# A change to a kernel

A Trainium2 kernel in Tile. Each change is traced through the code before it is run; then its result is given, and at the end why.

## The inputs

From the reference program:

~~~python
D_MODEL = 1024
BATCH = 1
SEQ = 512
DEPTH = 2
CHUNK = 64
N_MIXERS = 2
GLA_HEADS = 4
GLA_DK = D_MODEL // 2
GLA_DV = D_MODEL
GLA_DK_HEAD = GLA_DK // GLA_HEADS
GLA_DV_HEAD = GLA_DV // GLA_HEADS
GLA_GATE_RANK = 16
GLA_GATE_TAU = 16.0
GLA_IN_WIDTH = 2 * GLA_DK + 2 * GLA_DV + GLA_GATE_RANK
ATT_HEADS = 16
ATT_HEAD_DIM = D_MODEL // ATT_HEADS
LEFT_CHUNKS = 8
BAND = (LEFT_CHUNKS + 1) * CHUNK
MAX_REL = 128
N_REL = 2 * MAX_REL + 1
D_FF = 4 * D_MODEL
DEEPNORM_ALPHA = (2.0 * DEPTH) ** 0.25
DEEPNORM_BETA = (8.0 * DEPTH) ** -0.25
LN_EPS = 1e-5
RMS_EPS = 1e-6
NEG_INF = -1e30
N_GLA_LAYERS = (DEPTH + 1) // 2
N_ATT_LAYERS = DEPTH // 2
kernel_name = "hybrid_gla_chunkattn_deepnorm_adaln"
_drawn_inputs = setup_inputs
def setup_inputs(seed: int = 0) -> dict:
    key = jax.random.key(seed)
    ks = jax.random.split(key, 16)
    nrm = lambda k, shape, s: jax.random.normal(k, shape, jnp.float32) * s
    D = D_MODEL
    return {
        "x": nrm(ks[0], (BATCH, SEQ, D), 1.0),
        "c": nrm(ks[1], (BATCH, D), 1.0),
        "w_ada": nrm(ks[2], (DEPTH, D, 6 * D), 0.1 * D ** -0.5),
        "b_ada": nrm(ks[3], (DEPTH, 6 * D), 0.02),
        "ln_g": 1.0 + nrm(ks[4], (DEPTH, 2, D), 0.02),
        "ln_b": nrm(ks[5], (DEPTH, 2, D), 0.02),
        "gla_w_in": nrm(ks[6], (N_GLA_LAYERS, D, GLA_IN_WIDTH), D ** -0.5),
        "gla_w_gk2": nrm(ks[7], (N_GLA_LAYERS, GLA_GATE_RANK, GLA_DK), GLA_GATE_RANK ** -0.5),
        "gla_b_gk": nrm(ks[8], (N_GLA_LAYERS, GLA_DK), 0.1),
        "gla_g_norm": 1.0 + nrm(ks[9], (N_GLA_LAYERS, GLA_HEADS, GLA_DV_HEAD), 0.02),
        "gla_w_out": nrm(ks[10], (N_GLA_LAYERS, GLA_DV, D), DEEPNORM_BETA * GLA_DV ** -0.5),
        "att_w_in": nrm(ks[11], (N_ATT_LAYERS, D, 3 * D), D ** -0.5),
        "att_b_in": nrm(ks[12], (N_ATT_LAYERS, 3 * D), 0.02),
        "att_rel_bias": nrm(ks[13], (N_ATT_LAYERS, ATT_HEADS, N_REL), 0.2),
        "att_w_out": nrm(ks[14], (N_ATT_LAYERS, D, D), DEEPNORM_BETA * D ** -0.5),
        "ff_w1": nrm(jax.random.fold_in(ks[15], 0), (DEPTH, D, D_FF), D ** -0.5),
        "ff_w2": nrm(jax.random.fold_in(ks[15], 1), (DEPTH, D_FF, D), DEEPNORM_BETA * D_FF ** -0.5),
    }
def setup_inputs(seed=0):
    import zlib
    import numpy as np
    out = dict(_drawn_inputs(seed))
    spreads = {}
    factors = {'gla_b_gk': 6.713, 'gla_g_norm': 8.0, 'att_b_in': 7.867, 'att_rel_bias': 7.52}
    for name, (base, spread) in spreads.items():
        noise = np.random.default_rng([zlib.crc32(name.encode()), seed]).standard_normal(out[name].shape)
        drawn = base * np.exp(spread * noise) if base else spread * noise
        out[name] = __import__('jax').numpy.asarray(drawn.astype(out[name].dtype))
    for name, factor in factors.items():
        out[name] = (out[name] * factor).astype(out[name].dtype)
    return out
~~~

## The kernel

This version passes the check below. Parts that the changes do not touch are left out, as marked.

~~~python
from contextlib import ExitStack
import concourse.bass as bass
import concourse.tile as tile
import concourse.bass_isa as bass_isa
from concourse import mybir
from concourse.masks import make_identity
from concourse._compat import with_exitstack
F32 = mybir.dt.float32
F32R = mybir.dt.float32r
U32 = mybir.dt.uint32
AF = mybir.ActivationFunctionType
ALU = mybir.AluOpType
AX = mybir.AxisListType
P = 128
D = 1024
S = 512
KT = D // P
HT = S // 2
ALPHA = 4.0 ** 0.25
LN_EPS = 1e-5
RMS_EPS = 1e-6
NEG = -1e30
TAU = 16.0
C_ADA = 0
C_LNG = 96
C_LNB = 128
C_BGK = 160
C_GN = 164
C_BQ = 172
C_BK = 180
N_COL = 188
SH1, SC1, G1, SH2, SC2, G2 = range(6)
class InOrder:
    def __init__(self, tc, eng):
        self.tc, self.eng, self.prev = tc, eng, None
    def __getattr__(self, name):
        f = getattr(self.eng, name)
        def g(*a, **k):
            r = f(*a, **k)
            i = getattr(r, "ins", None)
            if i is not None:
                if self.prev is not None:
                    self.tc.add_manual_dep(i, self.prev.name,
                                           mybir.DependencyInfo(mybir.DependencyClass.NoSync, mybir.DependencyReason.DATA),
                                           reason="order")
                self.prev = i
            return r
        return g
@with_exitstack
def trunk(ctx, tc, xT, c, ada, cols, gk1, gk2, w_qk, w_v, w_g, w_go, a_qk, a_v, a_bv, a_tab,
          a_win, a_o, f1, f2, out):
    nc = tc.nc
    V, A, G, T = (InOrder(tc, e) for e in (nc.vector, nc.scalar, nc.gpsimd, nc.tensor))
    const = ctx.enter_context(tc.tile_pool(name="const", bufs=1))
    xpool = ctx.enter_context(tc.tile_pool(name="xpool", bufs=1))
    act = ctx.enter_context(tc.tile_pool(name="act", bufs=26))
    rawp = ctx.enter_context(tc.tile_pool(name="rawp", bufs=5))
    wp = ctx.enter_context(tc.tile_pool(name="wp", bufs=4))
    psp = ctx.enter_context(tc.tile_pool(name="psp", bufs=8, space=bass.MemoryType.PSUM))
    uid = [0]
    def nm(s):
        uid[0] += 1
        return f"{s}{uid[0]}"
    def bank():
        return psp.tile([P, S], F32, tag="ps", name=nm("ps"))
    def act_r():
        return act.tile([P, 2, S], F32R, tag="act", name=nm("ar"))
    def act_f():
        return act.tile([P, 2, S], F32, tag="act", name=nm("af"))
    def tt(eng, o, a, b, op):
        eng.tensor_tensor(out=o, in0=a, in1=b, op=op)
    def stt(o, a, s, b, op0, op1):
        V.scalar_tensor_tensor(out=o, in0=a, scalar=s, in1=b, op0=op0, op1=op1)
    def lo_of(eng, o, x, hi):
        return eng.tensor_tensor(out=o, in0=x, in1=hi.bitcast(F32), op=ALU.subtract)
    def mm3(ps, lhs, rhs, start, stop):
        T.matmul(ps, lhs[0], rhs[0], start=start, stop=False)
        T.matmul(ps, lhs[0], rhs[1], start=False, stop=False)
        T.matmul(ps, lhs[1], rhs[0], start=False, stop=stop)
    def tab_ln():
        A.preload_act_table_set("natural_log_exp_and_others")
    col = const.tile([P, N_COL], F32, name="col")
    csil = act.tile([P, D], F32, tag="act", name="csil")
    nc.sync.dma_start(out=csil, in_=c.to_broadcast([P, D]))
    A.activation(out=csil, in_=csil, func=AF.Silu)
    tab_ln()
    xs = [xpool.tile([P, S], F32, name=f"x{k}") for k in range(KT)]
    mods = const.tile([P, 2, 48], F32, name="mods")
    bq8 = const.tile([P, 8], F32, name="bq8")
    eps_rms = const.tile([P, 1], F32, name="eps_rms")
    ident = const.tile([P, P], F32, name="ident")
    ones_c = const.tile([P, P], F32, name="ones_c")
    ones_h = const.tile([P, P], F32, name="ones_h")
    def ada_unit(l, t, k):
        raw = rawp.tile([P, D], F32, tag="raw", name=nm("raw"))
        nc.sync.dma_start(out=raw, in_=ada[l, t * 8 + k])
        if (l, t, k) == (0, SH1, 0):
            nc.sync.dma_start(out=col, in_=cols)
            for ll in range(2):
                for ty in (SC1, G1, SC2, G2):
                    b = C_ADA + ll * 48 + ty * 8
                    G.tensor_scalar(out=col[:, b:b + 8], in0=col[:, b:b + 8], scalar1=1.0, scalar2=None, op0=ALU.add)
            G.tensor_scalar(out=bq8, in0=col[:, C_BQ:C_BQ + 8], scalar1=0.125, scalar2=None, op0=ALU.mult)
        if t == SC1 and l == 0:
            nc.sync.dma_start(out=xs[k], in_=xT[k * P:(k + 1) * P, :])
        i = t * 8 + k
        V.scalar_tensor_tensor(out=raw, in0=raw, scalar=1.0, in1=csil, op0=ALU.mult, op1=ALU.mult,
                               accum_out=mods[:, l, i:i + 1])
        tt(V, mods[:, l, i:i + 1], mods[:, l, i:i + 1], col[:, C_ADA + l * 48 + i:C_ADA + l * 48 + i + 1], ALU.add)
    def mod(l, t, k):
        return mods[:, l, t * 8 + k:t * 8 + k + 1]
    plan = []
    state = {"pos": 0, "look": 0}
    ready_w, ready_f = [], []
    def emit_unit():
        kind, what = plan[state["pos"]]
        state["pos"] += 1
        if kind == "a":
            ada_unit(*what)
            return
        raw = rawp.tile([P, D], F32, tag="raw", name=nm("raw"))
        nc.sync.dma_start(out=raw, in_=what)
        if kind in "ef":
            hi = act.tile([P, D], F32R, tag="act", name=nm("fhi"))
            lo = act.tile([P, D], F32R, tag="act", name=nm("flo"))
        else:
            hi = wp.tile([P, D], F32R, tag="whi", name=nm("whi"))
            lo = wp.tile([P, D], F32R, tag="wlo", name=nm("wlo"))
        if kind == "s":
            for q in range(2):
                A.copy(out=hi[:, q * S:(q + 1) * S], in_=raw[:, q * S:(q + 1) * S])
        else:
            A.copy(out=hi, in_=raw)
        lo_of(G if kind in "ps" else V, lo, raw, hi)
        (ready_f if kind == "f" else ready_w).append((hi, lo))
    def fill(n=None):
        n = state["look"] if n is None else n
        while len(ready_w) < n and state["pos"] < len(plan):
            emit_unit()
    later = []
    def next_w(f=True):
        for _ in range(2):
            if later:
                later.pop(0)()
        fill(1)
        r = ready_w.pop(0)
        if f:
            fill()
        return r
    def add_units(units, adas=(), per=1, kind="w"):
        adas = list(adas)
        for u in units:
            plan.append((kind, u))
            for _ in range(per):
                if adas:
                    plan.append(("a", adas.pop(0)))
        for a in adas:
            plan.append(("a", a))
    def add_out(units, fgs, adas=(), early=False, pool=0):
        adas = list(adas)
        for i, u in enumerate(units):
            if fgs and early and i > 3:
                plan.append(("f", fgs[i - 4]))
            plan.append(("e" if early and i < 4 else "p" if i < pool else "w", u))
            if fgs and not early and 1 < i < 6:
                plan.append(("f", fgs[i - 2]))
            if adas and i < 4:
                plan.append(("a", adas.pop(0)))
        for a in adas:
            plan.append(("a", a))
    def ada_list(l, *ts):
        return [(l, t, k) for t in ts for k in range(8)]
    for k in range(KT):
        plan.append(("a", (0, SH1, k)))
        plan.append(("a", (0, SC1, k)))
        plan.append(("s", w_qk[k]))
    add_units([w_v[k] for k in range(8)], ada_list(0, G1))
    add_units([w_g[k] for k in range(8)], ada_list(0, SC2, SH2), 2, kind="p")
    fg1 = lambda l: [f1[l, m] for m in range(4)]
    add_out([w_go[k] for k in range(8)], fg1(0), pool=2)
    def add_mlp(l, fgs, ad):
        ad = list(ad)
        for m in range(4, 8):
            plan.append(("w", f1[l, m]))
            plan.extend(("a", x) for x in ad[m - 4:m - 3])
        rest = [u for g in range(3) for u in [f2[l, g * 8 + m] for m in range(8)] + [f1[l, g * 8 + 8 + m] for m in range(8)]]
        add_units(rest, ad[4:])
        add_out([f2[l, 24 + m] for m in range(8)], fgs)
    add_mlp(0, [a_qk[0], a_qk[8], a_qk[1], a_qk[9]], ada_list(0, G2) + ada_list(1, SH1, SC1, G1, SC2, SH2, G2))
    add_units([a_v[k] for k in range(8)])
    for p in range(2, 8):
        add_units([a_qk[p], a_qk[8 + p]])
    add_out([a_o[k] for k in range(8)], fg1(1), early=True)
    add_mlp(1, [], [])
    def wk(w, k, n=P):
        return w[0][:, k * n:(k + 1) * n], w[1][:, k * n:(k + 1) * n]
    def uk(u, k, lo=0, hi=S):
        return u[k][:, 0, lo:hi], u[k][:, 1, lo:hi]
    def mtile(u, f=True):
        w = next_w(f)
        ps = bank()
        for k in range(KT):
            mm3(ps, wk(w, k), uk(u, k), k == 0, k == KT - 1)
        return ps
    def ln_cols(l, i, nxt):
# ... lines 206 to 209 left out
        if nxt is not None:
# ... lines 211 to 213 left out
            a1 = const.tile([P, 8], F32, name=nm("a1"))
            b1 = const.tile([P, 8], F32, name=nm("b1"))
            tt(G, a1, g, mS, ALU.mult)
            tt(G, b1, b, mS, ALU.mult)
            tt(G, b1, b1, mH, ALU.add)
            ag = const.tile([P, 8], F32, name=nm("ag"))
            ab = const.tile([P, 8], F32, name=nm("ab"))
            G.tensor_scalar(out=ag, in0=g, scalar1=ALPHA, scalar2=None, op0=ALU.mult)
            G.tensor_scalar(out=ab, in0=b, scalar1=ALPHA, scalar2=None, op0=ALU.mult)
            r.update(a=a1, b1=b1, ag=ag, ab=ab)
        return r
    cur = {}
    def boundary(src, l, gt, open_lnt, mk_cols, fg_evac, events=None, final=False):
        lnc = mk_cols()
        acc = act_f()
        accz, accq = acc[:, 0, :], acc[:, 1, :]
        shs = act_f()
        shift = shs[:, 0, :]
        nsq = [0]
        def sq_of(x, n):
            q = shs[:, 1, 0:n]
            if n < S:
                nsq[0] += 1
                q = shs[:, 1, (nsq[0] % 2) * HT:(nsq[0] % 2 + 1) * HT]
            A.activation(out=q, in_=x, func=AF.Square)
            return q
        pss, wts, left = {}, {}, {}
        def part(m, ks):
            if m not in pss:
                wts[m] = next_w(False)
                pss[m] = bank()
                left[m] = KT
            for k in ks:
                mm3(pss[m], wk(wts[m], k), uk(src, k), left[m] == KT, left[m] == 1)
                left[m] -= 1
        def ev(m):
            stt(xs[m], pss[m], mod(l, gt, m), xs[m], ALU.mult, ALU.add)
            if m == 1:
                tt(V, accz, xs[0], xs[1], ALU.add)
        def shift_mm():
            pm = bank()
            T.matmul(pm, ones_h, accz, start=True, stop=True)
            A.copy(out=shift, in_=pm)
            for j in (4, 5, 6, 7):
                tt(G, xs[j], xs[j], shift, ALU.subtract)
            for j in (0, 1):
                tt(V, xs[j], xs[j], shift, ALU.subtract)
        for e in (events or [(0, range(8)), (1, range(8)), (2, range(8)), "shift", (3, range(8))]):
            if e == "shift":
                shift_mm()
                continue
            if callable(e):
                e()
                continue
            part(*e)
            m = e[0]
            if left[m] == 0:
                ev(m)
                if m < 3:
                    fill(3)
        lnt = open_lnt()
        fill(4)
        ws = [next_w(False) for _ in range(4)]
        for m in (2, 3):
            tt(V, xs[m], xs[m], shift, ALU.subtract)
        tt(V, accz, xs[0], xs[1], ALU.add)
        A.activation(out=accq, in_=xs[0], func=AF.Square)
        tt(G, accq, accq, sq_of(xs[1], S), ALU.add)
        for m in (2, 3):
            tt(V, accz, accz, xs[m], ALU.add)
            tt(G, accq, accq, sq_of(xs[m], S), ALU.add)
        def half_mm(m, hf, ps, j):
            o = ps[:, j * HT:(j + 1) * HT]
            for k in range(KT):
                mm3(o, wk(ws[m - 4], k), uk(src, k, hf * HT, (hf + 1) * HT), k == 0, k == KT - 1)
        def half_ev(m, hf, ps, j):
            hs = slice(hf * HT, (hf + 1) * HT)
            xh = xs[m][:, hs]
            stt(xh, ps[:, j * HT:(j + 1) * HT], mod(l, gt, m), xh, ALU.mult, ALU.add)
            q = sq_of(xh, HT)
            tt(V, accz[:, hs], accz[:, hs], xh, ALU.add)
            tt(V if m == 7 or (final and hf and m > 5) else G, accq[:, hs], accq[:, hs], q, ALU.add)
        st = {}
        def tl(tag, bufs=2):
            return lnt.tile([P, HT], F32, tag=tag, bufs=bufs, name=nm(tag))
        def stats1(hf):
            hs = slice(hf * HT, (hf + 1) * HT)
            ps = bank()
            dm = ps[:, 0:HT]
            qm = ps[:, HT:S]
            T.matmul(dm, ones_c, accz[:, hs], start=True, stop=True)
            T.matmul(qm, ones_c, accq[:, hs], start=True, stop=True)
            d2 = tl("d2")
            A.activation(out=d2, in_=dm, func=AF.Square)
            mn = tl("mn", 1)
            A.copy(out=mn, in_=dm)
            tt(V, xs[0][:, hs], xs[0][:, hs], dm, ALU.subtract)
            ve = tl("ve", 1)
            stt(ve, qm, LN_EPS, d2, ALU.add, ALU.subtract)
            for k in (1, 3, 5, 7):
                tt(G, xs[k][:, hs], xs[k][:, hs], mn, ALU.subtract)
            ln = tl("d2")
            A.activation(out=ln, in_=ve, func=AF.Ln)
            y0 = tl("y0", 1)
            A.activation(out=y0, in_=ln, func=AF.Exp, scale=-0.5)
            for k in (2, 4):
                tt(V, xs[k][:, hs], xs[k][:, hs], dm, ALU.subtract)
            st[hf] = dm, ve, y0
        def stats2(hf):
            hs = slice(hf * HT, (hf + 1) * HT)
            dm, ve, y0 = st[hf]
            t = tl("d2")
            tt(V, t, y0, y0, ALU.mult)
            tt(V, xs[6][:, hs], xs[6][:, hs], dm, ALU.subtract)
            stt(t, t, -0.5, ve, ALU.mult, ALU.mult)
            y = tl("y")
            stt(y, t, 1.5, y0, ALU.add, ALU.mult)
            st[hf] = y
            for k in (1, 3, 5, 7):
                tt(G, xs[k][:, hs], xs[k][:, hs], y, ALU.mult)
        un = None if final else [act_r() for _ in range(KT)]
        us = {}
        def ap1(hf, p):
            ks = (2 * p, 2 * p + 1)
            hs = slice(hf * HT, (hf + 1) * HT)
            k = ks[0]
            tt(V, xs[k][:, hs], xs[k][:, hs], st[hf], ALU.mult)
            for k in ks:
                xh = xs[k][:, hs]
                a1, b1 = lnc["a"][:, k:k + 1], lnc["b1"][:, k:k + 1]
                us[k] = tl("u", 4)
                A.activation(out=un[k][:, 0, hs], in_=xh, func=AF.Identity, scale=a1, bias=b1)
                if k % 2:
                    V.tensor_scalar(out=us[k], in0=xh, scalar1=a1, scalar2=b1, op0=ALU.mult, op1=ALU.add)
                else:
                    A.activation(out=us[k], in_=xh, func=AF.Identity, scale=a1, bias=b1)
        def ap2(hf, p):
            hs = slice(hf * HT, (hf + 1) * HT)
            for k in (2 * p, 2 * p + 1):
                lo_of(V, un[k][:, 1, hs], us[k], un[k][:, 0, hs])
        def out_tile(hf, k, dve):
            hs = slice(hf * HT, (hf + 1) * HT)
            g, b = lnc["g"][:, k:k + 1], lnc["b"][:, k:k + 1]
            if k % 2 == 0:
                tt(V, xs[k][:, hs], xs[k][:, hs], st[hf], ALU.mult)
            o = tl("u", 4)
            if dve:
                V.tensor_scalar(out=o, in0=xs[k][:, hs], scalar1=g, scalar2=b, op0=ALU.mult, op1=ALU.add)
            else:
                A.activation(out=o, in_=xs[k][:, hs], func=AF.Identity, scale=g, bias=b)
            nc.sync.dma_start(out=out[k * P:(k + 1) * P, hs], in_=o)
        pa = {}
        for m in range(4, 8):
            pa[m] = bank()
            half_mm(m, 0, pa[m], 0)
            half_ev(m, 0, pa[m], 0)
        pb = {m: bank() for m in range(4, 8)}
        half_mm(4, 1, pb[4], 0)
        stats1(0)
        stats2(0)
        half_ev(4, 1, pb[4], 0)
        half_mm(5, 1, pb[5], 0)
        if final:
            order = (0, 1, 2, 4, 3, 6, 5, 7)
            for m in (5, 6, 7):
                if m > 5:
# ... lines 380 to 399 left out
        half_ev(7, 1, pb[7], 0)
        fw = [ready_f.pop(0) for _ in range(4)]
        def fg(hf, pf, ks):
            for k in ks:
                for i in range(4):
                    mm3(pf[i // 2][:, (i % 2) * HT:(i % 2 + 1) * HT], wk(fw[i], k), uk(un, k, hf * HT, (hf + 1) * HT),
                        k == 0 and i % 2 == 0, k == KT - 1 and i % 2 == 1)
        fa = [bank(), bank()]
        fg(0, fa, (0, 1))
# ... lines 409 to 421 left out
        for hf, pf in ((0, fa), (1, fb)):
            fill(1 + hf)
            rest = None
            for i in range(4):
                nxt = fg_evac(i, pf[i // 2][:, (i % 2) * HT:(i % 2 + 1) * HT], hf * HT, (hf + 1) * HT, True)
                if rest:
                    rest()
                rest = nxt
            rest()
        for k in range(KT):
            later.append(lambda k=k: A.activation(out=xs[k], in_=xs[k], func=AF.Identity, scale=lnc["ag"][:, k:k + 1],
                                                  bias=lnc["ab"][:, k:k + 1]))
        return un
    def gla():
        es = ExitStack()
        gc = es.enter_context(tc.tile_pool(name="gc", bufs=1))
        gt = es.enter_context(tc.tile_pool(name="gt", bufs=2))
        gk2_sb = gc.tile([48, S], F32, name="gk2_sb")
        gk_raw = gc.tile([P, KT, 16], F32, name="gk_raw")
        gk_sb = gc.tile([48, S], F32, name="gk_sb")
        rmask = gc.tile([P, S], F32, name="rmask")
        sel = gc.tile([P, S], F32, name="sel")
        at = [gc.tile([P, S], F32, name=f"at{i}") for i in range(2)]
        u = [act_r() for _ in range(KT)]
        pss = [bank() for _ in range(8)]
        for k in range(KT):
            w = next_w()
            A.activation(out=u[k][:, 0, :], in_=xs[k], func=AF.Identity, scale=mod(0, SC1, k), bias=mod(0, SH1, k))
            uf = gt.tile([P, S], F32, tag="t1", name=nm("uf"))
            V.tensor_scalar(out=uf, in0=xs[k], scalar1=mod(0, SC1, k), scalar2=mod(0, SH1, k), op0=ALU.mult, op1=ALU.add)
            lo_of(V, u[k][:, 1, :], uf, u[k][:, 0, :])
            for m in range(8):
# ... lines 454 to 458 left out
            if k == 1:
# ... lines 460 to 463 left out
                gk_t = wp.tile([P, D], F32R, tag="whi", name="gk_w")
# ... lines 465 to 491 left out
        A.copy(out=gk_sb, in_=pg[0:48, :])
# ... lines 493 to 497 left out
        def prep(h):
# ... lines 499 to 501 left out
            e = gt.tile([P, S], F32, tag="t1", name=nm("e"))
            A.activation(out=e, in_=pz, func=AF.Abs, bias=bcol)
            L = gt.tile([P, S], F32, tag="t2", name=nm("L"))
# ... lines 505 to 508 left out
            cum = gt.tile([P, 4, P], F32, tag="t3", name=nm("cum"))
            cumf = cum.rearrange("p b t -> p (b t)")
            V.tensor_tensor_scan(out=cumf, data0=rmask, data1=L, initial=0.0, op0=ALU.mult, op1=ALU.add)
            M = gt.tile([P, 4, P], F32, tag="t2", name=nm("M"))
            Mf = M.rearrange("p b t -> p (b t)")
            tt(V, M, cum, cum[:, :, 63:64].to_broadcast([P, 4, P]), ALU.subtract)
            dd = gc.tile([P, 3], F32, name=nm("dec"))
            tt(V, dd, M[:, 0:3, 127:128].rearrange("p a b -> p (a b)"),
               cum[:, 1:4, 63:64].rearrange("p a b -> p (a b)"), ALU.add)
            e1 = gt.tile([P, S], F32, tag="t1", name=nm("e1"))
            e2 = gt.tile([P, S], F32, tag="t3", name=nm("e2"))
# ... lines 520 to 530 left out
        def s1(h):
# ... lines 532 to 547 left out
            kt = gt.tile([P, 3 * P], F32, tag="kt", bufs=2, name=nm("kt"))
# ... lines 549 to 568 left out
        def s3a(h):
# ... lines 570 to 572 left out
            for d in range(2):
# ... lines 574 to 580 left out
                s = gt.tile([P, S], F32, tag="t1", name=nm("s"))
# ... lines 582 to 584 left out
            sqa = gt.tile([P, S], F32, tag="t3", name=nm("sqa"))
            tt(V, sqa, sq[0], sq[1], ALU.add)
            sqs[h] = sqa
        def s3b(h):
            ofs[h] = act_f()
            for d in range(2):
                c0 = C_GN + h * 2 + d
                stt(ofs[h][:, d, :], pos_[h][d], col[:, c0:c0 + 1], ys[h], ALU.mult, ALU.mult)
        o, ys, ofs = [], {}, {}
        def s4a(h):
            pm = bank()
            T.matmul(pm, ones_h, sqs[h], start=True, stop=True)
            y0 = gt.tile([P, S], F32, tag="y0", name=nm("y0"))
            A.activation(out=y0, in_=pm, func=AF.Ln, bias=eps_rms)
            A.activation(out=y0, in_=y0, func=AF.Exp, scale=-0.5)
            ve = gt.tile([P, S], F32, tag="t2", name=nm("ve"))
            V.tensor_scalar(out=ve, in0=pm, scalar1=RMS_EPS, scalar2=None, op0=ALU.add)
            t = gt.tile([P, S], F32, tag="t1", name=nm("t"))
            tt(V, t, y0, y0, ALU.mult)
            stt(t, t, -0.5, ve, ALU.mult, ALU.mult)
            stt(y0, t, 1.5, y0, ALU.add, ALU.mult)
            ys[h] = y0
        def s4b(h):
            rr = [act_r(), act_r()]
            for d in range(2):
                tt(V, sgs[h][:, d, :], sgs[h][:, d, :], ofs[h][:, d, :], ALU.mult)
                A.copy(out=rr[d][:, 0, :], in_=sgs[h][:, d, :])
            for d in range(2):
                lo_of(V, rr[d][:, 1, :], sgs[h][:, d, :], rr[d][:, 0, :])
            o.extend(rr)
        gps = {}
        def gmm(m):
            if m % 2 == 0:
                sgs[m // 2] = act_f()
            gps[m] = mtile(u, m < 6)
        def silu(m):
            A.activation(out=sgs[m // 2][:, m % 2, :], in_=gps[m], func=AF.Silu)
        def vpass(n, hooks):
            pv = [bank() for _ in range(4)]
# ... lines 624 to 630 left out
            for i in range(4):
                if i % 2:
                    V.tensor_copy(v[i][:, n, :], pv[i])
                else:
                    A.copy(out=v[i][:, n, :], in_=pv[i])
        nop = lambda: None
        vpass(0, [lambda: prep(0), lambda: prep(1), nop, nop])
        vpass(1, [lambda: prep(2), lambda: prep(3), lambda: s1(0), lambda: s1(1)])
        seq = {0: [lambda: silu(0), lambda: s2(0)],
               1: [lambda: silu(1), lambda: s3a(0), lambda: s2(1)],
               2: [lambda: silu(2), lambda: s1(2), lambda: s3a(1)],
               3: [lambda: silu(3), lambda: s2(2), lambda: s1(3), tab_ln, lambda: s4a(0), lambda: s4a(1), lambda: s3b(0), lambda: s3b(1)],
               4: [lambda: silu(4), lambda: s2(3), lambda: s3a(2), lambda: s4b(0)],
               5: [lambda: silu(5), lambda: s3a(3), lambda: s4b(1)],
               6: [tab_ln, lambda: s4a(2), lambda: s3b(2), lambda: s4a(3), lambda: fill(3), lambda: s4b(2), lambda: s3b(3), lambda: silu(6)],
               7: [lambda: silu(7), lambda: s4b(3), tab_ln]}
        for m in range(8):
            gmm(m)
            for f in seq[m]:
                f()
        ev = [(0, range(4)), (1, range(4)), (0, (4, 5)), (1, (4, 5)), (0, (6, 7)), (1, (6, 7)), (2, range(8)), (3, range(4)), "shift", (3, range(4, 8))]
        return o, ev, es
    qs, ks = [None] * 8, [None] * 8
    def hi_lo(t, f, h0, h1):
        A.copy(out=t[:, 0, h0:h1], in_=f[:, h0:h1])
        lo_of(V, t[:, 1, h0:h1], f[:, h0:h1], t[:, 0, h0:h1])
    def evac_qk(p, is_k, ps, h0, h1, split=False):
        lst = ks if is_k else qs
        if lst[p] is None:
            lst[p] = act_r()
        t = lst[p]
        f = cur["tmp"].tile([P, S], F32, tag="h32", bufs=2, name=nm("f"))
        if is_k:
            b, sc = col[:, C_BK + p:C_BK + p + 1], 1.0
        else:
            b, sc = bq8[:, p:p + 1], 0.125
        A.activation(out=f[:, h0:h1], in_=ps, func=AF.Identity, scale=sc, bias=b)
        if split:
            return lambda: hi_lo(t, f, h0, h1)
        hi_lo(t, f, h0, h1)
    def att(u):
        es = ExitStack()
        ac = es.enter_context(tc.tile_pool(name="ac", bufs=1))
        ab_ = es.enter_context(tc.tile_pool(name="ab", bufs=2))
        cur["tmp"] = ab_
        vt = [ac.tile([P, 8, 192], F32, name=f"vt{i}") for i in range(4)]
        for i in range(4):
            G.memset(vt[i][:, :, 64:128], 1.0)
        tab_c = ac.tile([P, 16], F32, name="tab_c")
        nc.sync.dma_start(out=tab_c, in_=a_tab.to_broadcast([P, 16]))
        ng = ac.tile([P, 16], F32, name="ng")
        G.tensor_scalar(out=ng, in0=tab_c, scalar1=-1.0, scalar2=None, op0=ALU.mult)
        sab = {}
        def s_pre(h):
            sA, sB = act_f(), act_f()
            b = sB[:, 0, 256:S]
            nc.sync.dma_start(out=b, in_=a_win[h])
            G.memset(b[64:128, 0:64], NEG)
            sab[h] = sA, sB, b
        W = [S, 384, 256, P]
        st, mbs, sps = {}, {}, {}
        def s_mm(h):
            p, r0 = h // 2, (h % 2) * 64
            rows = slice(r0, r0 + 64)
            q, k = qs[p], ks[p]
            pss = [bank()[:, 0:S], bank()[:, 0:384]]
            pl = bank()
            pss += [pl[:, 0:256], pl[:, 256:S]]
            for j in range(4):
                ps = pss[j]
                n = max(W[j], 256)
                mm3(ps[:, 0:n], (k[rows, 0, j * P:(j + 1) * P], k[rows, 1, j * P:(j + 1) * P]),
                    (q[rows, 0, S - n:S], q[rows, 1, S - n:S]), True, True)
            sps[h] = pss
        def s_a(h):
            sA, sB, b = sab[h]
            sAf = sA.rearrange("p a b -> p (a b)")
            s = [sAf[:, 0:S], sAf[:, S:S + 384], sB[:, 0, 0:256], sAf[:, S + 384:2 * S]]
            for j in range(4):
                ps = sps[h][j]
                off = max(W[j], 256) - W[j]
                nb = min(W[j], 256)
                stt(s[j][:, 0:nb], ps[:, off:off + nb], ng[:, h:h + 1], b[:, 0:nb], ALU.add, ALU.add)
                if W[j] > 256:
                    A.copy(out=s[j][:, 256:W[j]], in_=ps[:, 256:W[j]])
            mx = sB[:, 1, :]
            V.tensor_copy(mx[:, 0:P], s[0][:, 0:P])
            tt(V, mx[:, P:S], s[0][:, P:S], s[1], ALU.max)
            tt(V, mx[:, 256:S], mx[:, 256:S], s[2], ALU.max)
            tt(V, mx[:, 384:S], mx[:, 384:S], s[3], ALU.max)
            mb = ab_.tile([P, S], F32, tag="mb", name=nm("mb"))
            G.partition_all_reduce(mb, mx, P, bass_isa.ReduceOp.max)
            tt(G, s[0], s[0], mb, ALU.subtract)
            st[h] = (s, sAf)
            mbs[h] = mb
        def s_b(h):
            s_b1(h)
            s_b2(h)
        def s_b1(h):
            s, sAf = st[h]
            mb = mbs[h]
            tt(V, s[1], s[1], mb[:, P:S], ALU.subtract)
            tt(V, s[2], s[2], mb[:, 256:S], ALU.subtract)
            tt(V, s[3], s[3], mb[:, 384:S], ALU.subtract)
        def s_b2(h):
            s, sAf = st[h]
            A.activation(out=sAf, in_=sAf, func=AF.Exp)
            A.activation(out=s[2], in_=s[2], func=AF.Exp)
        def pv(h):
            p = h // 2
            c0 = (h % 2) * 64
            ps = bank()
            s = st[h][0]
            for j in range(4):
                T.matmul(ps[:, j * P:S], vt[j][:, p, c0:c0 + P], s[j], start=(j == 0), stop=(j == 3))
            return ps
        o = []
        fin = {}
        def fin1(p, pa, pb):
            s = ab_.tile([P, S], F32, tag="h32", name=nm("s"))
            A.copy(out=s[0:64, :], in_=pa[64:128, :])
            A.copy(out=s[64:128, :], in_=pb[0:64, :])
            y = ab_.tile([P, S], F32, tag="mb", name=nm("y"))
            A.activation(out=y, in_=s, func=AF.Ln)
            A.activation(out=y, in_=y, func=AF.Exp, scale=-1.0)
            fin[p] = s, y, pa, pb
        def fin2(p):
            s, y, pa, pb = fin[p]
            tt(V, s, s, y, ALU.mult)
            V.tensor_scalar(out=s, in0=s, scalar1=-1.0, scalar2=2.0, op0=ALU.mult, op1=ALU.add)
            tt(V, y, y, s, ALU.mult)
            tt(V, s[0:64, :], pa[0:64, :], y[0:64, :], ALU.mult)
            tt(V, s[64:128, :], pb[64:128, :], y[64:128, :], ALU.mult)
        def fin3(p):
            s = fin[p][0]
            r = act_r()
            A.copy(out=r[:, 0, :], in_=s)
            lo_of(V, r[:, 1, :], s, r[:, 0, :])
            o.append(r)
        def finish(p, pa, pb):
            fin1(p, pa, pb)
            fin2(p)
            fin3(p)
        bv = act_f()
        nc.sync.dma_start(out=bv.rearrange("p a b -> p (a b)"), in_=a_bv.to_broadcast([P, D]))
        def vpass(n, hooks):
# ... lines 777 to 784 left out
            for i in range(4):
                ov = vt[i][:, n * 4:(n + 1) * 4, :].rearrange("p a (b c) -> p a b c", c=64)[:, :, 0:3:2, :]
                tt(V, ov, pvb[i].rearrange("p (a b c) -> p a b c", b=2, c=64),
                   bv[:, n, :].rearrange("p (a b c) -> p a b c", b=2, c=64), ALU.add)
        def both(*fs):
            def f():
                for x in fs:
                    x()
            return f
        nop = lambda: None
        s_pre(0)
        s_pre(1)
        vpass(0, [nop, nop, lambda: s_mm(0), lambda: s_a(0)])
        vpass(1, [lambda: s_mm(1), both(lambda: s_b(0), lambda: s_a(1)), nop, nop])
        prev = None
        for p in range(6):
            pq = mtile(u, False)
            s_pre(2 * p + 2)
            s_pre(2 * p + 3)
            if prev:
                fin1(*prev)
                fin2(p - 1)
            s_b1(2 * p + 1)
            s_mm(2 * p + 2)
            evac_qk(p + 2, 0, pq, 0, S)
            if prev:
                fin3(p - 1)
            s_a(2 * p + 2)
            s_b2(2 * p + 1)
            if p < 5:
                fill(2)
            pk = mtile(u, False)
            s_mm(2 * p + 3)
            evac_qk(p + 2, 1, pk, 0, S)
            s_a(2 * p + 3)
            s_b1(2 * p + 2)
            s_b2(2 * p + 2)
            fill(2)
            prev = (p, pv(2 * p), pv(2 * p + 1))
        s_pre(14)
        s_pre(15)
        hold = {}
        def e_pv(h):
            def f():
                hold[h] = pv(h)
            return f
        def t1():
            s_mm(14)
            fin1(*prev)
            fin2(5)
            s_b1(13)
            s_a(14)
            fin3(5)
            s_b2(13)
            fill(3)
        def t2():
            s_mm(15)
            s_b1(14)
            s_a(15)
            s_b2(14)
        ev = [t1, (0, range(5)), t2, e_pv(12), e_pv(13), lambda: fill(3), lambda: fin1(6, hold[12], hold[13]), lambda: fin2(6),
              lambda: fin3(6), lambda: s_b(15), (1, range(6)), (0, (5,)), (2, range(6)),
              e_pv(14), e_pv(15), lambda: finish(7, hold[14], hold[15]), lambda: fill(2), (3, range(7)),
              (0, (6, 7)), (1, (6, 7)), (2, (6, 7)), (3, (7,)), "shift"]
        return o, ev, es
    def mlp_fns():
        hs = []
        def evac_h(i, ps, h0, h1, split=False):
            if i == len(hs):
                hs.append(act_r())
            h = hs[i]
            f = cur["tmp"].tile([P, S], F32, tag="h32", bufs=2, name=nm("h32"))
            r = cur["tmp"].tile([P, S], F32, tag="r32", bufs=2, name=nm("r32"))
            A.activation(out=r[:, h0:h1], in_=ps, func=AF.Relu)
            tt(V, f[:, h0:h1], r[:, h0:h1], r[:, h0:h1], ALU.mult)
            if split:
                return lambda: hi_lo(h, f, h0, h1)
            hi_lo(h, f, h0, h1)
        def run(u, l):
            for g in range(4):
                for m in range(8):
                    if g or m >= 4:
                        evac_h(g * 8 + m, mtile(u), 0, S)
                cur = hs[g * 8:g * 8 + 8]
                if g < 3:
                    for m in range(8):
                        ps = mtile(cur)
                        stt(xs[m], ps, mod(l, G2, m), xs[m], ALU.mult, ALU.add)
            return hs[24:]
        return evac_h, run
    def opener(es, n):
        def f():
            if es is not None:
                es.close()
            e = ExitStack()
            cur["es"] = e
            cur["tmp"] = e.enter_context(tc.tile_pool(name=f"lnt{n}", bufs=1))
            return cur["tmp"]
        return f
    def same():
        return cur["tmp"]
    o, ev, es = gla()
    evac_h, run = mlp_fns()
    u = boundary(o, 0, G1, opener(es, 0), lambda: ln_cols(0, 0, (0, SH2, SC2)), evac_h, ev)
    hs = run(u, 0)
    u = boundary(hs, 0, G2, same, lambda: ln_cols(0, 1, (1, SH1, SC1)),
                 lambda i, ps, h0, h1, split: evac_qk(i // 2, i % 2, ps, h0, h1, split))
    cur["es"].close()
    o, ev, es = att(u)
    evac_h, run = mlp_fns()
    u = boundary(o, 1, G1, opener(es, 1), lambda: ln_cols(1, 0, (1, SH2, SC2)), evac_h, ev)
    hs = run(u, 1)
    boundary(hs, 1, G2, same, lambda: ln_cols(1, 1, None), None, final=True)
    cur["es"].close()
def kernel(**inputs):
    import numpy as np
    import concourse.bacc as bacc
    from concourse.bass_utils import run_bass_kernel_spmd
    a = {k: np.asarray(v) for k, v in inputs.items()}
    cont = np.ascontiguousarray
    def mt(w):
        k, m = w.shape
        return w.reshape(k // (8 * P), 8, P, m // P, P).transpose(0, 3, 2, 1, 4).reshape(-1, P, 8 * P)
    def half(w):
        return w.reshape(4, 2, P, 2, S).transpose(3, 0, 2, 1, 4).reshape(8, P, 2 * S)
    colsT = lambda v: v.reshape(-1, P).T
    gw = a["gla_w_in"][0]
    aw = a["att_w_in"][0]
    tab = a["att_rel_bias"][0]
    idx = np.clip(np.arange(256)[None, :] - np.arange(P)[:, None], -128, 128) + 128
    d = {
        "xT": a["x"][0].T,
        "c": a["c"],
        "ada": a["w_ada"].transpose(0, 2, 1).reshape(2, 48, P, D),
        "cols": np.concatenate([colsT(a["b_ada"]), colsT(a["ln_g"]), colsT(a["ln_b"]), colsT(a["gla_b_gk"]),
                                colsT(a["gla_g_norm"]), colsT(a["att_b_in"][0, :2 * D])], axis=1),
        "gk1": gw[:, 3072:].reshape(8, P, 16).transpose(1, 0, 2),
        "gk2": a["gla_w_gk2"][0],
        "w_qk": gw[:, :D].reshape(8, P, D),
        "w_v": half(gw[:, D:2 * D]),
        "w_g": mt(gw[:, 2 * D:3 * D]),
        "w_go": mt(a["gla_w_out"][0]),
        "a_qk": mt(aw[:, :2 * D]),
        "a_v": half(aw[:, 2 * D:]),
        "a_bv": a["att_b_in"][:, 2 * D:],
        "a_tab": tab[:, 256][None, :],
        "a_win": tab[:, idx],
        "a_o": mt(a["att_w_out"][0]),
        "f1": np.stack([mt(w) for w in a["ff_w1"]]),
        "f2": np.stack([mt(w) for w in a["ff_w2"]]),
    }
    d = {k: cont(v) for k, v in d.items()}
    nc = bacc.Bacc("TRN2", target_bir_lowering=False, num_devices=1)
    args = [nc.dram_tensor(k, v.shape, mybir.dt.from_np(v.dtype), kind="ExternalInput").ap() for k, v in d.items()]
    args.append(nc.dram_tensor("out", (D, S), F32, kind="ExternalOutput").ap())
    with tile.TileContext(nc) as tc:
# ... lines 941 to 944 left out
~~~

## The check

Each version is built for the chip and then run in the instruction-level simulator with its race detector on. The run must end, and the outputs must be finite and agree with the reference within bounds. A version can fail by a data race, a semaphore race, a deadlock, NaN or inf, wrong values, a read of memory that it has not written, or a refusal by the build. The simulator fills memory that was never written with NaN and refuses most reads of bytes that still belong to an earlier tile. Tile gives a tile its slot at its first write; tiles of one tag take their slots in the order in which the code first writes them, while other ready work may be reordered; a deadlock over slots is found when the kernel is built.

## Change 1, to the kernel above

~~~diff
--- before.py
+++ after.py
@@ -137,6 +137,9 @@
         n = state["look"] if n is None else n
         while len(ready_w) < n and state["pos"] < len(plan):
             emit_unit()
+    def fill_f(n):
+        while len(ready_f) < n:
+            emit_unit()
     later = []
     def next_w(f=True):
         for _ in range(2):
@@ -154,13 +157,9 @@
             for _ in range(per):
                 if adas:
                     plan.append(("a", adas.pop(0)))
-        for a in adas:
-            plan.append(("a", a))
     def add_out(units, fgs, adas=(), early=False, pool=0):
         adas = list(adas)
         for i, u in enumerate(units):
-            if fgs and early and i > 3:
-                plan.append(("f", fgs[i - 4]))
             plan.append(("e" if early and i < 4 else "p" if i < pool else "w", u))
             if fgs and not early and 1 < i < 6:
                 plan.append(("f", fgs[i - 2]))
@@ -168,6 +167,8 @@
                 plan.append(("a", adas.pop(0)))
         for a in adas:
             plan.append(("a", a))
+        if early:
+            plan.extend(("f", u) for u in fgs)
     def ada_list(l, *ts):
         return [(l, t, k) for t in ts for k in range(8)]
     for k in range(KT):
@@ -182,16 +183,15 @@
         ad = list(ad)
         for m in range(4, 8):
             plan.append(("w", f1[l, m]))
-            plan.extend(("a", x) for x in ad[m - 4:m - 3])
         rest = [u for g in range(3) for u in [f2[l, g * 8 + m] for m in range(8)] + [f1[l, g * 8 + 8 + m] for m in range(8)]]
-        add_units(rest, ad[4:])
+        add_units(rest, ad)
         add_out([f2[l, 24 + m] for m in range(8)], fgs)
-    add_mlp(0, [a_qk[0], a_qk[8], a_qk[1], a_qk[9]], ada_list(0, G2) + ada_list(1, SH1, SC1, G1, SC2, SH2, G2))
+    add_mlp(0, [a_qk[0], a_qk[8], a_qk[1], a_qk[9]], ada_list(0, G2) + ada_list(1, SH1, SC1, G1, SC2, SH2))
     add_units([a_v[k] for k in range(8)])
     for p in range(2, 8):
         add_units([a_qk[p], a_qk[8 + p]])
     add_out([a_o[k] for k in range(8)], fg1(1), early=True)
-    add_mlp(1, [], [])
+    add_mlp(1, [], ada_list(1, G2))
     def wk(w, k, n=P):
         return w[0][:, k * n:(k + 1) * n], w[1][:, k * n:(k + 1) * n]
     def uk(u, k, lo=0, hi=S):
@@ -224,7 +224,6 @@
         return r
     cur = {}
     def boundary(src, l, gt, open_lnt, mk_cols, fg_evac, events=None, final=False):
-        lnc = mk_cols()
         acc = act_f()
         accz, accq = acc[:, 0, :], acc[:, 1, :]
         shs = act_f()
@@ -255,10 +254,14 @@
             T.matmul(pm, ones_h, accz, start=True, stop=True)
             A.copy(out=shift, in_=pm)
             for j in (4, 5, 6, 7):
-                tt(G, xs[j], xs[j], shift, ALU.subtract)
+                if j > 5 or "shift" in events:
+                    tt(G, xs[j], xs[j], shift, ALU.subtract)
+                else:
+                    tt(V, xs[j], xs[j], shift, ALU.subtract)
             for j in (0, 1):
                 tt(V, xs[j], xs[j], shift, ALU.subtract)
-        for e in (events or [(0, range(8)), (1, range(8)), (2, range(8)), "shift", (3, range(8))]):
+        events = events or [(0, range(8)), (1, range(8)), (2, range(8)), "shift", (3, range(8))]
+        for e in events:
             if e == "shift":
                 shift_mm()
                 continue
@@ -269,19 +272,23 @@
             m = e[0]
             if left[m] == 0:
                 ev(m)
-                if m < 3:
+                if m < 3 and "shift" in events:
                     fill(3)
+        lnc = mk_cols()
         lnt = open_lnt()
         fill(4)
         ws = [next_w(False) for _ in range(4)]
-        for m in (2, 3):
-            tt(V, xs[m], xs[m], shift, ALU.subtract)
-        tt(V, accz, xs[0], xs[1], ALU.add)
-        A.activation(out=accq, in_=xs[0], func=AF.Square)
-        tt(G, accq, accq, sq_of(xs[1], S), ALU.add)
-        for m in (2, 3):
-            tt(V, accz, accz, xs[m], ALU.add)
-            tt(G, accq, accq, sq_of(xs[m], S), ALU.add)
+        def start_acc():
+            for m in (2, 3):
+                tt(V, xs[m], xs[m], shift, ALU.subtract)
+            tt(V, accz, xs[0], xs[1], ALU.add)
+            A.activation(out=accq, in_=xs[0], func=AF.Square)
+            tt(G, accq, accq, sq_of(xs[1], S), ALU.add)
+            for m in (2, 3):
+                tt(V, accz, accz, xs[m], ALU.add)
+                tt(G, accq, accq, sq_of(xs[m], S), ALU.add)
+        if "shift" in events:
+            start_acc()
         def half_mm(m, hf, ps, j):
             o = ps[:, j * HT:(j + 1) * HT]
             for k in range(KT):
@@ -366,7 +373,12 @@
         for m in range(4, 8):
             pa[m] = bank()
             half_mm(m, 0, pa[m], 0)
+            if m == 4 and "shift" not in events:
+                shift_mm()
+                start_acc()
             half_ev(m, 0, pa[m], 0)
+            if "shift" not in events:
+                fill_f(m - 3)
         pb = {m: bank() for m in range(4, 8)}
         half_mm(4, 1, pb[4], 0)
         stats1(0)
@@ -685,7 +697,6 @@
             sA, sB = act_f(), act_f()
             b = sB[:, 0, 256:S]
             nc.sync.dma_start(out=b, in_=a_win[h])
-            G.memset(b[64:128, 0:64], NEG)
             sab[h] = sA, sB, b
         W = [S, 384, 256, P]
         st, mbs, sps = {}, {}, {}
@@ -747,10 +758,10 @@
         o = []
         fin = {}
         def fin1(p, pa, pb):
-            s = ab_.tile([P, S], F32, tag="h32", name=nm("s"))
+            sy = act_f()
+            s, y = sy[:, 0, :], sy[:, 1, :]
             A.copy(out=s[0:64, :], in_=pa[64:128, :])
             A.copy(out=s[64:128, :], in_=pb[0:64, :])
-            y = ab_.tile([P, S], F32, tag="mb", name=nm("y"))
             A.activation(out=y, in_=s, func=AF.Ln)
             A.activation(out=y, in_=y, func=AF.Exp, scale=-1.0)
             fin[p] = s, y, pa, pb
@@ -811,15 +822,14 @@
                 fin3(p - 1)
             s_a(2 * p + 2)
             s_b2(2 * p + 1)
-            if p < 5:
-                fill(2)
+            fill(2)
             pk = mtile(u, False)
             s_mm(2 * p + 3)
             evac_qk(p + 2, 1, pk, 0, S)
             s_a(2 * p + 3)
-            s_b1(2 * p + 2)
-            s_b2(2 * p + 2)
-            fill(2)
+            if p < 5:
+                s_b(2 * p + 2)
+                fill(2)
             prev = (p, pv(2 * p), pv(2 * p + 1))
         s_pre(14)
         s_pre(15)
@@ -830,22 +840,35 @@
             return f
         def t1():
             s_mm(14)
-            fin1(*prev)
-            fin2(5)
-            s_b1(13)
+            s_b1(12)
             s_a(14)
-            fin3(5)
-            s_b2(13)
-            fill(3)
+            s_b2(12)
+            fill(2)
+            s_b(13)
         def t2():
             s_mm(15)
-            s_b1(14)
             s_a(15)
-            s_b2(14)
-        ev = [t1, (0, range(5)), t2, e_pv(12), e_pv(13), lambda: fill(3), lambda: fin1(6, hold[12], hold[13]), lambda: fin2(6),
-              lambda: fin3(6), lambda: s_b(15), (1, range(6)), (0, (5,)), (2, range(6)),
-              e_pv(14), e_pv(15), lambda: finish(7, hold[14], hold[15]), lambda: fill(2), (3, range(7)),
-              (0, (6, 7)), (1, (6, 7)), (2, (6, 7)), (3, (7,)), "shift"]
+            fill(2)
+            fin1(*prev)
+            s_b(14)
+            fin2(5)
+        def t3():
+            s_b1(15)
+            fin3(5)
+            s_b2(15)
+            fill(3)
+        def t4():
+            fin1(6, hold[12], hold[13])
+        def t5():
+            fin1(7, hold[14], hold[15])
+            fin2(6)
+            fin3(6)
+            fin2(7)
+            fin3(7)
+            fill(4)
+        ev = [t1, (0, range(5)), t2, e_pv(12), (1, range(5)), e_pv(13), t3, (2, range(3)), t4, e_pv(14), (2, (3, 4)), e_pv(15), t5,
+              (0, (5,)), (1, (5,)), (2, (5,)), (3, range(6)), (0, (6,)), (1, (6,)), (2, (6,)), (3, (6,)),
+              (0, (7,)), (1, (7,)), (2, (7,)), (3, (7,))]
         return o, ev, es
     def mlp_fns():
         hs = []
@@ -912,6 +935,8 @@
     aw = a["att_w_in"][0]
     tab = a["att_rel_bias"][0]
     idx = np.clip(np.arange(256)[None, :] - np.arange(P)[:, None], -128, 128) + 128
+    idx[64:, :64] = tab.shape[1]
+    tabx = np.concatenate([tab, np.full((16, 1), NEG, np.float32)], axis=1)
     d = {
         "xT": a["x"][0].T,
         "c": a["c"],
@@ -928,7 +953,7 @@
         "a_v": half(aw[:, 2 * D:]),
         "a_bv": a["att_b_in"][:, 2 * D:],
         "a_tab": tab[:, 256][None, :],
-        "a_win": tab[:, idx],
+        "a_win": tabx[:, idx],
         "a_o": mt(a["att_w_out"][0]),
         "f1": np.stack([mt(w) for w in a["ff_w1"]]),
         "f2": np.stack([mt(w) for w in a["ff_w2"]]),
~~~

### Trace

1. The hunks in order.
- `fill_f(n)` added: emits plan units until `ready_f` holds n.
- `add_units` drops its trailing `adas` loop.
- `add_out(early=True)` places the four "f" units after all eight `a_o` units.
- `add_mlp` spreads all `ad` over `rest`; `(1, G2)` moves from MLP 0 to MLP 1, so `csil` (tag "act", 26 slots) lives longer.
- `mk_cols()` moves after the events.
- `shift_mm` uses V for xs[4], xs[5] when "shift" is not an event. `start_acc` becomes a function, called after `half_mm(4, 0, ...)` in that case, and `fill_f(m - 3)` follows each `half_ev`.
- The NEG memset is replaced by host data (`tabx`, `idx`).
- `fin1` takes s and y from one "act" tile instead of "h32" and "mb".
- Attention loop: `fill(2)` also at p=5; `s_b(12)` deferred; new tail t1..t5 and event list.

2. Does the dropped loop lose ada units? `w_v`: 8 units, 8 adas. `w_g`: 8 units at per=2, 16 adas. MLP 0: `rest` has 3×16 = 48 units, `ad` has 8+5×8 = 48. MLP 1: 48 units, 8 adas. All are placed, and layer 1's six types are all covered.

3. Is `mods` for G2 written before it is read? `rest[0]` is `f2[l,0]`, followed by ada `(l,G2,0)`, then `f2[l,1]`. The reader is `stt(xs[m], ps, mod(l, G2, m), ...)` after `mtile(cur)`. `next_w` pops `f2[l,m]` and then calls `fill()` with `state["look"]`. With look at least 1, `fill` must pass ada m to reach the next weight, so the write is traced before the `stt`. With look 0 the read would precede the write. The printed code only initialises look to 0. The key is held in a mutable dict, and `mtile(u, m < 6)` switches the default `fill()` on and off, which would be pointless at 0. The assignment must lie in left-out lines and cannot be read here; this stays as a residual doubt.

4. Other ada uses. `(1,SH1)`, `(1,SC1)` are ad[8:24], before boundary 2. `(1,G1)`, `(1,SC2)`, `(1,SH2)` end with rest[47], before boundary 3. `mk_cols()` now runs later, and its results are first used in `ap1` or `out_tile`, still after it.

5. Do the 26 "act" slots suffice in attention, with `csil` live, `sy` added and "e" tiles one step earlier? Start of p=0: csil 1, u 8, q/k of pair 1: 2, heads 0 and 1: 4, sum 15. Middle trip p=1: sB4, sB5 17; sy 18; q3 19; r0 20; sy ends 19; sA4 20; pair 2 ends after `s_mm(5)` 18; k3 19; sA5 20; `pv` frees 4, 16. Each trip adds one output.

6. Last trip, p=5, at the new `fill(2)`. `ready_w` held a_qk[7] and a_qk[15]; one was popped, so `a_o[0]` of kind "e" takes hi and lo. Live: csil 1, u 8 (pk still to come), pair 6: 2, q7 1, heads 10 and 11: 4, head 12: 2, sB13 1, o0..o4 5. That is 24, and the sy of pair 4 ended in `fin3(4)`. Adding hi and lo gives 26, exactly the pool. The older peak with sy and r4 is 24. No wait on a later tile is needed. `vpass` may leave more ready weights, but `fill(2)` brings the count to 2 by the end of p=0.

7. Tail counts. After the loop: csil 1, pair 7: 2, heads 12, 13: 4, o 5, a_o[0] 2 = 14. sB14, sB15 16; t1: sA14 17, a_o[1] 19. t2: pair 7 ends 17, sA15 18, a_o[2] 20, sy5 21. `pv(12)`, `pv(13)` bring it to 17. t3: r5, sy5 ends, a_o[3]: 19. sy6 20, then heads 14 and 15 end. No crowding there.

8. Boundary 3 holds csil, o 8, acc, shs, f 8 = 19 before `un`'s 8 tiles. Could that deadlock, since 27 exceeds 26? The order of `ap1` against `half_mm(7, 1)` is in left-out lines. Boundary 1 of the passing version holds the same set: csil (adas follow), o 8, acc, shs and eight f tiles emitted by `fill(4)`. It goes through the same code, so the same peak has already been satisfied.

9. "mb" slots (2): mb14 in `s_a(14)` needs mb12 released, and `s_b1(12)` precedes it in t1. mb15 needs mb13, read in `s_b(13)` at the end of t1. At p=5, `s_a(13)` needs mb11, read by `s_b1(11)` earlier.

10. PSUM, 8 banks. t1: pv10, pv11 plus 3 for `s_mm(14)` = 5. Part 0, then `s_mm(15)`: 6; after `fin2(5)` only part 0. pv12, part 1, pv13, part 2, pv14, pv15: 7. t5 frees four, part 3 makes 4. Each open group has its own bank, so no start flag clears another group's bits; the Trainium skill's PSUM page says the clear covers a whole bank.

11. Operands exist in order. Parts with `range(5)` need o[0..4], present. `(0,(5,))` follows `fin3(5)` in t3; 6 and 7 follow t5. Counts of k: m=0 and 1: 5+1+1+1; m=2: 3+2+1+1+1; m=3: 6+1+1; all 8. `pv(12)`..`pv(15)` come after s_b of 12 (t1), 13 (t1), 14 (t2), 15 (t3).

12. Plan positions. t3 readies a_o[2..4]; t5 adds 5 and 6; part 3 pops 3; `fill(4)` adds 7 and stops before the f units. Four `next_w(False)` pops emit nothing. `fill_f(1)`..`fill_f(4)` then emit one f each, matching the four `ready_f.pop(0)`. No earlier fill reaches an f.

13. Late shift: `accz` is written at `ev(1)`; `shift_mm` reads it, subtracts from xs[4..7], 0 and 1, and `start_acc` handles 2 and 3 before rewriting accz. `half_ev(4, 0)` adds into xs[4] afterwards. The algebra is unchanged. `"shift" in events` compares tuples and functions harmlessly.

14. Mask: index 257 selects the appended NEG column, 258 wide, for rows 64..127, columns 0..63, the bytes the memset covered. dtype is float32; `a_tab` still reads `tab`.

15. `fin1` reads PSUM on ScalarE and writes SBUF; `fin2` has one PSUM input per VectorE op with its SBUF operand in matching partitions. Both are legal under the Trainium skill's PSUM page. `ab` loses users and gains none.

16. Weighing: the riskiest new access is the `a_o[0]` pair at p=5, closed by exactly 26 slots with `sy` of pair 4 ended in `fin3(4)`. The only open doubt is the unseen look value behind the G2 reads, which points to a read of unwritten memory if zero. The forecast is a pass.

Verdict before the run: it passes the check (chance of passing: 80 in 100).

### Result

The version passed the check.

## Why change 1 passed

A near version deadlocked:

~~~text
DeadlockException: Deadlock detected!
Tile raw1124_6887 (needed by I-6888, InstDMACopy from kernel.py::122) is waiting for a slot of tag 'raw' of pool 'rawp' (bufs=5); all of that tag's slots are held by raw1098_6733, raw1101_6739, raw1108_6791, raw1111_6797, raw1121_6881.
Tile y1094_6706 (needed by I-6707, InstActivation from kernel.py::39) is waiting for a slot of tag 'mb' of pool 'ab' (bufs=2); all of that tag's slots are held by mb1087_6657, mb1092_6700.
If the tiles on a line above must be live at the same time, raise bufs= for their tag or give some of them another tag.
  line 943, in kernel: with tile.TileContext(nc) as tc:
~~~

From that version to this one (the hunks that bear on the fault; 11 others are left out):

~~~diff
--- before.py
+++ after.py
@@ -745,8 +759,8 @@
         fin = {}
         def fin1(p, pa, pb):
-            s = ab_.tile([P, S], F32, tag="h32", name=nm("s"))
+            sy = act_f()
+            s, y = sy[:, 0, :], sy[:, 1, :]
             A.copy(out=s[0:64, :], in_=pa[64:128, :])
             A.copy(out=s[64:128, :], in_=pb[0:64, :])
-            y = ab_.tile([P, S], F32, tag="mb", name=nm("y"))
             A.activation(out=y, in_=s, func=AF.Ln)
             A.activation(out=y, in_=y, func=AF.Exp, scale=-1.0)
@@ -827,27 +841,33 @@
         def t1():
             s_mm(14)
+            s_b1(12)
             s_a(14)
-            s_b1(13)
-            s_b2(13)
+            s_b2(12)
+            fill(2)
+            s_b(13)
         def t2():
             s_mm(15)
             s_a(15)
+            fill(2)
             fin1(*prev)
+            s_b(14)
             fin2(5)
+        def t3():
+            s_b1(15)
             fin3(5)
-        def t3():
-            e_pv(12)()
-            e_pv(13)()
+            s_b2(15)
             fill(3)
-            s_b1(14)
-            s_b2(14)
         def t4():
             fin1(6, hold[12], hold[13])
+        def t5():
+            fin1(7, hold[14], hold[15])
             fin2(6)
             fin3(6)
-            s_b(15)
-        ev = [t1, (0, range(3)), t2, (0, (3, 4)), t3, (1, range(5)), t4, (0, (5,)), (1, (5,)), lambda: fill(3), (2, range(6)),
-              e_pv(14), (0, (6,)), (1, (6,)), (2, (6,)), e_pv(15), lambda: finish(7, hold[14], hold[15]), (3, range(7)),
-              (0, (7,)), (1, (7,)), (2, (7,)), (3, (7,)), "shift"]
+            fin2(7)
+            fin3(7)
+            fill(4)
+        ev = [t1, (0, range(5)), t2, e_pv(12), (1, range(5)), e_pv(13), t3, (2, range(3)), t4, e_pv(14), (2, (3, 4)), e_pv(15), t5,
+              (0, (5,)), (1, (5,)), (2, (5,)), (3, range(6)), (0, (6,)), (1, (6,)), (2, (6,)), (3, (6,)),
+              (0, (7,)), (1, (7,)), (2, (7,)), (3, (7,))]
         return o, ev, es
     def mlp_fns():
~~~

The weakest place is pool `ab`, tag "mb", two slots, in the attention tail. `t2` calls `s_a(15)`, so the buffers of heads 14 and 15 fill both slots, and then calls `fin1(*prev)`.

In the near version `fin1` took y from "mb" as well. `s_b1(14)`, the last reader of head 14's buffer, was traced only in `t3`, behind `fin2(5)`. `V` chains VectorE operations in code order, and `fin2(5)` needs y. So y waited for a slot, that slot for `s_b1(14)`, `s_b1(14)` for `fin2(5)`, and `fin2(5)` for y. The message shows it: `y1094_6706` waits, held by `mb1087_6657` and `mb1092_6700`. That these two are heads 14 and 15 is read from the numbering (likely). The `raw` line is likely a consequence: the `A.copy` operations that read raw tiles are chained behind y's activation.

This version draws both from `sy = act_f()`, so y takes no "mb" slot, and it traces `s_b(14)` before `fin2(5)`. Either edit alone would likely break this cycle; neither was run alone. The price is one "act" tile for each `fin1` call (two are live at once in `t5`), and the tail stays within 26.

The deciding rule is in the code and message: a tag's slot returns only after its readers, and the in-order wrapper may not place a needed reader behind the waiter.

On a chip. No chip run of this version is shown, and a pass in the simulator leaves that open.

The trace in hindsight. The forecast was right. Step 9 came nearest: it counts the two "mb" slots for heads 14 and 15, and step 1 records that `fin1` left that tag. No step joins the two, so what the move of y prevents was not named. Step 16 ranks the "act" peak of 26 at p=5 first; that count recomputes, as do the tail, bank and plan counts.

Step 8 is false in "eight f tiles emitted by `fill(4)`": in boundary 1 the earlier `fill(3)` calls already emit at least six, leaving `fill(4)` at most two. Its total of 19 stands.

Step 3 rested on an unseen look value, and step 8 on left-out `ap1` order. The pass settles both for this build.

To carry over. When a tail is reordered under in-order engine wrappers, list for each tag with few slots who holds them at every new allocation, and check that the releasing reader is not queued behind an operation that needs the new tile.
